# A change to a kernel

A Trainium2 kernel in raw Bass. Each change is traced through the code before it is run; then its result is given, and at the end why.

## The inputs

From the reference program:

~~~python
D_MODEL = 1024
BATCH = 1
SEQ = 1024
DEPTH = 2
DEC_BATCH = 8
DEC_SEQ = 1
PAST_LEN = 1024
PAGE_SIZE = 128
N_A_LAYERS = DEPTH // 2
N_B_LAYERS = DEPTH - N_A_LAYERS
D_RNN = D_MODEL
LRU_HEADS = 8
LRU_BLOCK = D_RNN // LRU_HEADS
LRU_CONV_W = 4
LRU_C = 8.0
N_HEADS = 16
HEAD_DIM = 64
N_KV_HEADS = 4
GROUP = N_HEADS // N_KV_HEADS
Q_WIDTH = N_HEADS * HEAD_DIM
L_CMP = 32
D_CMP = 16
CMP_HIDDEN = 128
L_SEL = 64
TOP_N = 8
WINDOW = 512
Q_BLOCK = 128
ROT_DIM = HEAD_DIM // 4
ROPE_THETA = 500000.0
N_KV_SLOTS = 4
D_FF = 3 * D_MODEL
FFN_CONV_W = 3
N_MOD = 6
EPS = 1e-6
NEG_INF = -1e30
FORCED_SCORE = 1e6
kernel_name = 'hawk_nsa_yoco_decode_step'
~~~

The reference program's inputs, by name, type and shape:

~~~text
x_prompt: float32 [1, 1024, 1024]
x_sample: float32 [8, 1, 1024]
c_prompt: float32 [1, 1024]
c_sample: float32 [8, 1024]
cache_nsa_kv: float32 [80, 128, 4, 4, 64]
page_table: int32 [8, 8]
state_nsa_win: float32 [8, 512, 2, 4, 64]
state_lru_h: float32 [1, 8, 1024]
state_lru_conv: float32 [1, 8, 3, 1024]
state_ffn_conv: float32 [2, 8, 2, 6144]
w_mod: float32 [2, 1024, 6144]
b_mod: float32 [2, 6144]
g_norm: float32 [2, 4, 1024]
w_lru_in: float32 [1, 1024, 2048]
b_lru_in: float32 [1, 2048]
w_lru_conv: float32 [1, 4, 1024]
b_lru_conv: float32 [1, 1024]
w_lru_gate: float32 [1, 2, 8, 128, 128]
b_lru_gate: float32 [1, 2, 1024]
lru_lambda: float32 [1, 1024]
w_lru_out: float32 [1, 1024, 1024]
g_kv: float32 [1024]
w_mod_kv: float32 [1024, 2048]
b_mod_kv: float32 [2048]
w_kv: float32 [1024, 1536]
pe_cmp: float32 [2, 32, 64]
w_cmp1: float32 [2, 2048, 128]
b_cmp1: float32 [2, 128]
w_cmp2: float32 [2, 128, 64]
w_nsa_qg: float32 [1, 1024, 1072]
w_nsa_out: float32 [1, 1024, 1024]
w_ffn_in: float32 [2, 1024, 6144]
w_ffn_conv: float32 [2, 3, 6144]
b_ffn_conv: float32 [2, 6144]
w_ffn_out: float32 [2, 3072, 1024]
~~~

## The kernel

This version passes the check below. Parts that the changes do not touch are left out, as marked.

~~~python
import numpy as np
import concourse.bass as bass
from concourse import mybir
F32 = mybir.dt.float32
F32R = mybir.dt.float32r
I32 = mybir.dt.int32
ALU = mybir.AluOpType
ACT = mybir.ActivationFunctionType
AXX = mybir.AxisListType.X
ds = bass.ds
P = 128
D = 1024
KT = D // P
NPR = 1024
NS = 8
TOK = NPR + NS
NCH = 3
CH = TOK // NCH
NC = 1 + NS
# ... lines 20 to 35 left out
SCALE = 0.125
# ... lines 37 to 48 left out
T_Q = T_KV + 12
T_O = T_Q + 9
T_FFN1 = T_O + 8
NW = T_FFN1 + 72
def c3(ap):
    return ap.rearrange("p (c n) -> p c n", c=NCH)
def after(eng, sem, count):
    if not (isinstance(count, int) and count <= 0):
        eng.wait_ge(sem, count)
def rolled(eng, first, last, body):
    body(first)
    if last - first == 2:
        body(first + 1)
    elif last - first > 2:
        with eng.Fori(first + 1, last) as i:
            body(i)
def build(nc, a, o):
# ... lines 66 to 84 left out
    ident = sb("ident", [P, P])
# ... lines 86 to 94 left out
    mark, dmark, pmark = misc[0:1, 3:4], misc[0:1, 4:5], misc[0:1, 5:6]
    k_new = sb("k_new", [P, 2, 2, NS])
    spots["v_new"] = at[0]
    v_new = sb("v_new", [NS, 2, 256])
# ... lines 99 to 117 left out
    X = view("X", 4, [P, KT, TOK])
# ... lines 119 to 121 left out
    OS = [view("o_lo", 2, [P, KT, TOK], F32R), view("o_hi", 3, [P, KT, TOK], F32R)]
# ... lines 123 to 125 left out
    O1 = view("O1", 1, [P, KT, TOK])
# ... lines 127 to 138 left out
    L = pack([("lu", [P, TOK + 3], F32), ("uc", [P, TOK], F32), ("hs", [P, TOK], F32), ("tr", [P, TOK], F32),
# ... lines 140 to 149 left out
    perm = kvbuf("perm", [P, P], F32, 65536)
# ... lines 151 to 168 left out
    C = pack([("w1k", [P, 16, P], F32), ("w1v", [P, 16, P], F32), ("w2", [P, 2, 64], F32), ("pe", [P, 64], F32),
# ... lines 170 to 175 left out
    OC = view("oc", 2, [P, KT, TOK])
    vall = view("vall", 0, [P, NS, PAGES, 256])
    sbuf_s = [view(f"pages{i}", 3 + i, [P, PAGES, 768]) for i in range(2)]
    skw = [view(f"kwin{i}", 3 + i, [P, 2, 512], F32, 24576) for i in range(2)]
    vwin = view("vwin", 3, [P, NS, 4, 256])
    pT = view("pT", 4, [P, 13, P])
    pnT = view("pnT", 4, [NS, 2, P], F32, 13 * 512)
    s_s = view("s_s", 4, [P, 1025], F32, 28672)
    wo_raw = view("wo_raw", 4, [P, 1024], F32, 8192)
    WO = (view("wo_hi", 4, [P, 1024], F32R, 12288), view("wo_lo", 4, [P, 1024], F32R, 16384))
# ... lines 186 to 195 left out
    (sw1k, sw2, sE, kcs, s_c, s_hm, s_smp, sg48, sgate, snm, ssum, sim_, stop_, sim2, ssel, pnew, ptab) = run_of(
        spots["rms"], spots["rms"] + 3 * 4128,
        [("sw1k", [P, 16, P], F32), ("sw2", [P, 2, 64], F32), ("sE", [NS, P], F32), ("kcs", [P, 2, 63], F32), ("s_c", [P, 64], F32),
         ("s_hm", [P, 16], F32), ("s_smp", [P, NS], F32), ("sg48", [P, 3, 16], F32), ("sgate", [P, 3], F32), ("snm", [P, 3], F32),
         ("ssum", [P, 3], F32), ("sim_", [P, 17], F32), ("stop_", [P, 8], F32), ("sim2", [P, 17], F32), ("ssel", [P, 17], F32),
         ("pnew", [P, 2, NS], F32), ("ptab", [1, NS * PAGES], I32)])
    aw0 = wbase
    vcs, qp0, qp1 = run_of(aw0 + 3776, aw0 + 16384, [("vcs", [P, NS, 256], F32), ("qpad0", [P, NS, 2, 32], F32),
                                                     ("qpad1", [P, NS, 2, 32], F32)])
    sw1v = sb("sw1v", [P, 16, P], offset=aw0 + 16384)
    qpad = [qp0, qp1]
    shid = sb("shid", [P, 2, 4, 64], offset=aw0)
    s_w = sb("s_w", [P, 513], offset=aw0 + 3776 + 2 * 8192)
    PA = nc.alloc_psum_tensor("PA", [P, NCH, 512], F32).ap()
    PB = nc.alloc_psum_tensor("PB", [P, NCH, 512], F32).ap()
    PC = nc.alloc_psum_tensor("PC", [P, 512], F32).ap()
    PD = nc.alloc_psum_tensor("PD", [P, 512], F32).ap()
    PS = [PA, PB]
    S = {}
    def sem(n):
        if n not in S:
            S[n] = nc.alloc_semaphore(n)
        return S[n]
# ... lines 219 to 228 left out
    def rows_of(pe, landed, bank, cs=csil, tiles=mt, loaded="mt_in"):
# ... lines 230 to 235 left out
    def fold_of(pe, evicted, out, rows=mr, f=fold):
# ... lines 237 to 250 left out
    def row_out(act, p, bank, rows=mr):
# ... lines 252 to 256 left out
        dst = modT[:, t:t + n, :] if isinstance(d0, int) else modT[:, ds(t, n), :]
        bias = vec[:, t:t + n] if isinstance(d0, int) else vec[:, ds(t, n)]
# ... lines 259 to 270 left out
        src = a["mw"][t:t + 2] if isinstance(p, int) else a["mw"][ds(t, 2)]
# ... lines 272 to 295 left out
    def square(act, n, k, src):
        if k >= 3:
            act.wait_ge(sem("acc_added"), 7 * (n // 2) + k - 2)
        out = sq_of(n, k)
        act.activation(c3(out) if src.ndim == 3 else out, src, ACT.Square).then_inc(sem("nsq_ready"), 1)
# ... lines 301 to 305 left out
    def warm(pe, bank, products):
        for _ in range(products):
            pe.matmul(bank[:, 0:P], ident, ident, start=True, stop=True, skip_group_check=True)
# ... lines 309 to 330 left out
    FFN_EV = {0: 24, 1: 72 + 12 + 9 + 8}
    FFN_DONE = {0: 24, 1: 149}
# ... lines 333 to 335 left out
        E0, D0, t0 = FFN_EV[l], FFN_DONE[l], (T_FFN0, T_FFN1)[l]
        act.wait_ge(sem("x_spill"), (64, 192)[l])
        def pair(c, p, mod):
            n = c * PAIRS + (p + FT * l)
            for b, u in enumerate(("ua", "ub")):
                if p == 0:
                    act.wait_ge(sem("tile_done"), c * 16 + (D0 + b + 1) - 8 * (0 if isinstance(c, int) and c == 0 else 1))
                else:
                    act.wait_ge(sem("tile_done"), c * 16 + (D0 + 2 * p + b + 1))
                if isinstance(c, int) and c == CHUNKS - 1 and p == PAIRS - 1 and b == 1:
                    continue
                after(act, sem("conv_done"), n * 2 - (1 - b))
                act.activation(c3(F[u][:, 2:2 + WIDE]), PS[(D0 + b) % 2][:, :, 0:CW], ACT.Copy).then_inc(sem("ev_act"), 1)
            if mod:
                row_out(act, c * PAIRS + (p + 12), PC)
            act.wait_ge(sem("conv_done"), n * 2 + 1)
            act.activation(F["gel"], F["za"], ACT.Gelu_apprx_tanh).then_inc(sem("gelu_ready"), 1)
        def first_sums():
            for n in range(KT):
                act.wait_ge(sem("tile_done"), D0 + 10 + n + 1)
# ... lines 356 to 366 left out
        t0 = (T_FFN0, T_FFN1)[l]
# ... lines 368 to 393 left out
                    dve.wait_ge(sem("tile_done"), c * 16 + (D0 + 2 * p + b + 1))
# ... lines 395 to 399 left out
                                      ALU.mult).then_inc(sem("ev_act"), 1)
                    dve.drain()
                else:
                    dve.wait_ge(sem("ev_act"), (c * 8 + (FFN_EV[l] + 2 * p + b + 1)))
# ... lines 404 to 447 left out
                dve.wait_ge(sem("tile_done"), c * 16 + (D0 + 10 + n + 1 if not (first == "last") else D0 + 8 + n + 1))
# ... lines 449 to 463 left out
                    dve.wait_ge(sem("tile_done"), D0 + 10 + KT)
# ... lines 465 to 482 left out
        t0 = (T_FFN0, T_FFN1)[l]
# ... lines 484 to 493 left out
                pe.wait_ge(sem("w_split"), w + b + 1)
# ... lines 495 to 497 left out
                    pe.wait_ge(sem("ev_act"), c * 8 + (E0 + 2 * p + b - 1))
# ... lines 499 to 501 left out
                pe.wait_ge(sem("w_split"), w + 1)
                pe.wait_ge(sem("g_ready"), c * PAIRS + (3 + FT * l))
                for b in range(2):
                    pe.wait_ge(sem("ev_act"), c * 8 + (E0 + b + 7))
# ... lines 506 to 519 left out
                            mm.then_inc(sem("tile_done"), 1)
# ... lines 521 to 523 left out
                pe.wait_ge(sem("w_split"), w + d + 1)
                for b in range(2):
                    if d == 0:
                        pe.wait_ge(sem("ev_act"), c * 8 + (E0 + b + 9))
# ... lines 528 to 559 left out
        use, at_use = {}, 0
# ... lines 561 to 579 left out
            act.wait_ge(sem("tile_done"), KV_DONE + n + 1)
# ... lines 581 to 583 left out
            act.activation(c3(kb[n % 2]), PS[n % 2][:, :, 0:CW], ACT.Copy).then_inc(sem("ev_act"), 1)
# ... lines 585 to 613 left out
            pe.wait_ge(sem("w_split"), T_KV + n + 1)
            pe.wait_ge(sem("ev_act"), KV_EV + n - 1)
# ... lines 616 to 625 left out
    def kv_dve(dve):
# ... lines 627 to 632 left out
            dve.wait_ge(sem("ev_act"), KV_EV + n + 1)
# ... lines 634 to 638 left out
        def used(n):
# ... lines 640 to 646 left out
            elif n in ROT:
# ... lines 648 to 651 left out
                for c in range(3):
                    u = USE[n] + c
                    dve.wait_ge(sem("aux_done"), u + 1)
                    cs = slice(c * CH, (c + 1) * CH)
# ... lines 656 to 682 left out
        dve.wait_ge(sem("tile_done"), KV_DONE + 12)
# ... lines 684 to 722 left out
                act.wait_ge(sem("tile_done"), KV_DONE + 12)
# ... lines 724 to 742 left out
            pe.wait_ge(sem("w_split"), T_Q + n + 1)
            pe.wait_ge(sem("ev_act"), Q_EV + n - 1)
# ... lines 745 to 755 left out
            act.wait_ge(sem("tile_done"), Q_DONE + n + 1)
            after(act, sem("q_scaled"), n)
            act.activation(c3(q_rows(n)), PS[n % 2][:, :, 0:CW], ACT.Copy).then_inc(sem("ev_act"), 1)
# ... lines 759 to 765 left out
            dve.wait_ge(sem("ev_act"), Q_EV + n + 1)
# ... lines 767 to 793 left out
    def stage_c_pe(pe):
# ... lines 795 to 802 left out
        pe.wait_ge(sem("ev_act"), Q_EV + 8)
        compress_pe(pe, lambda kv, m: K2[kv][:, m, :, :], [PB[:, 0, :], PB[:, 1, :]]).then_inc(sem("cmp_mm"), 1)
        pe.wait_ge(sem("b1_rows"), 1)
        for kv in range(2):
            mm = pe.matmul(PD[:, 64 + kv:65 + kv], flat(C["ct"])[:, kv * P:(kv + 1) * P], fold2[:, 0:1], start=True, stop=True,
                           skip_group_check=True)
# ... lines 809 to 811 left out
        pe.wait_ge(sem("ev_act"), Q_EV + 9)
# ... lines 813 to 883 left out
    def select_blocks(dve, im, out, top, im2, n, rows=P):
# ... lines 885 to 907 left out
    def stage_c_dve(dve):
        dve.wait_ge(sem("cmp_mm"), 4)
        for half in range(2):
            hs = slice(64 * half, 64 * half + 64)
# ... lines 912 to 919 left out
        def shifted(u):
            i = u % QT
            ps, s3 = blocks(PA[:, u % 2, :], i), blocks(pbuf[u % 2][:, 0:512], i)
            edge = slice(max(0, 8 * i - 1), seen(i))
            dve.wait_ge(sem("sc_done"), u + 1)
            if u >= 2:
                dve.wait_ge(sem("pg_ready"), u - 1)
            dve.tensor_tensor(ps[:, :, edge], ps[:, :, edge], bc(C["cadd"][:, i, edge]), ALU.add)
            dve.drain()
            dve.tensor_reduce(C["cm"], ps, AXX, ALU.max)
            dve.drain()
            dve.tensor_tensor(s3, ps, bn(C["cm"], i), ALU.subtract).then_inc(sem("cs_ready"), 1)
            dve.drain()
            dve.memset(dmark, 0.0).then_inc(sem("sc_read"), 1)
        shifted(0)
        for u in range(16):
            t, i = u // QT, u % QT
            pb = pbuf[u % 2]
            s3 = blocks(pb[:, 0:512], i)
# ... lines 939 to 944 left out
            dve.tensor_reduce(C["cs"], s3, AXX, ALU.add)
            dve.drain()
            if i == 0:
                dve.tensor_scalar(C["cs"], C["cs"], 1e-30, None, ALU.max)
# ... lines 949 to 951 left out
            dve.tensor_tensor(s3, s3, bn(C["cs"], i), ALU.mult).then_inc(sem("pc_done"), 1)
# ... lines 953 to 956 left out
            q4 = C["im0"].rearrange("p h (j q) -> p h j q", q=4)
# ... lines 958 to 992 left out
        for dst, src in ((cosT, a["cos_packed"]), (sinT, a["sin_packed"])):
# ... lines 994 to 997 left out
        for i, dst in enumerate((qpk, qsw)):
# ... lines 999 to 1046 left out
    def att_pe(pe):
# ... lines 1048 to 1052 left out
        def scores(g):
            r, t, i = BLOCKS[GROUPS[g][0]]
            after(pe, sem("max_done"), 2 * (g - 1))
            for b, k, x, n, w in runs(g, False):
                for half in range(2):
                    hs = slice(64 * half, 64 * half + 64)
# ... lines 1059 to 1124 left out
    def att_dve(dve):
        def maxima(g):
# ... lines 1127 to 1129 left out
            for half in range(2):
# ... lines 1131 to 1134 left out
                for b, k, x, n, w in runs(g, True):
                    ps, pb = PS[half][:, g % 2, n * P:(n + w) * P], ring[half][:, x * P:(x + w) * P]
                    nm = nmx[:, (2 * j + b) % 16, half:half + 1]
                    first = 3e38 if k == branch_tiles(i, b)[0] else nm
# ... lines 1139 to 1147 left out
        def copy_out(g):
            dve.wait_ge(sem("t1_done"), g + 1)
            after(dve, sem("pv_done"), g - 1)
            to, of = half_rows(g, 1)
            dve.tensor_copy(to, of).then_inc(sem("pt_even_ready"), 1)
        def add(j):
            r, t, i = BLOCKS[j]
            dve.wait_ge(sem("pv_done"), LAST_GROUP[j] + 1)
            dst = OC[:, r + 4 * t, i * P:(i + 1) * P]
            dve.tensor_tensor(dst, dst, PS[j % 2][:, 2, 0:P], ALU.add).then_inc(sem("oc_added"), 1)
# ... lines 1158 to 1169 left out
    def stage_c_pool(pool):
        for u in range(16):
# ... lines 1172 to 1179 left out
            pool.tensor_tensor(blocks(pb[:, 512:1024], i), blocks(pb[:, 0:512], i),
                               gtok[:, i, t * 8:t * 8 + 8].unsqueeze(2).broadcast_to([P, 8, seen(i)]), ALU.mult).then_inc(sem("pg_ready"), 1)
# ... lines 1182 to 1195 left out
    PG = 768
    FILL = (PAGES + 1) * 16
    def new_rows(pe, s, b, out, rhs_of):
        q = s // 2
        for t in range(2):
# ... lines 1201 to 1206 stand in the diff
        def rows(bank, c0, n, s):
            q = 32 * (s // 2)
            return bank[q:q + 32, c0:c0 + n]
        def key_rows():
            pe.wait_ge(sem("qpad_ready"), 2)
            for q in range(0, NS, 2):
                for b in range(2):
                    for s in (q, q + 1):
                        new_rows(pe, s, 1, rows(PA[:, 2, :], b, 1, s), lambda t: k_new[:, b, t, s:s + 1])
        for s in range(NS + 1):
            if s < NS:
                big = sbuf_s[s % 2]
# ... lines 1219 to 1222 left out
                for kv in range(2):
                    for m in range(16):
                        rhs = big[:, :, kv * 256 + (m % 8) * 32:kv * 256 + (m % 8) * 32 + 32].rearrange("p j (g b) -> p j g b", b=8)
                        dst = out[kv][:, :, 1:65] if m < 8 else out[kv][:, :, 0:64]
                        mm = pe.matmul(dst.rearrange("p g (j b) -> p j g b", b=8), (sw1k if kv == 0 else sw1v)[:, m, :],
                                       rhs, start=(m == 0), stop=(m == 15), skip_group_check=True)
# ... lines 1229 to 1231 left out
            if s >= 1:
# ... lines 1233 to 1235 left out
                for half in range(2):
                    pe.matmul(PC[64 * half:64 * half + 64, 0:126], sw2[:, 0, :], shid[:, 0, half:4:2, 0:63], start=True,
                              stop=True, skip_group_check=True)
                for g in range(4):
                    mm = pe.matmul(PD[0:63, g * 64:(g + 1) * 64], shid[:, 1, g, 0:63], sw2[:, 1, :], start=True, stop=True,
# ... lines 1241 to 1262 stand in the diff
                    s = 4 * half + q
                    mm = pe.matmul(PB[32 * q:32 * q + 32, 2 * half, 0:256], p_of(slice(32 * (s // 2), 32 * (s // 2) + 32)), v_of(s),
                                   start=start, stop=stop, skip_group_check=True)
            return mm
# ... lines 1267 to 1291 stand in the diff
                act.wait_ge(sem("skc_done"), s)
            for kv in range(2):
# ... lines 1294 to 1314 stand in the diff
        dve.drain()
        for b, src in enumerate((ts, QR[:, :, NPR:TOK])):
            for par in range(2):
                for t in range(2):
                    for half in range(2):
                        hs = slice(64 * half, 64 * half + 64)
                        c0 = 16 * par + 8 * t + 4 * half
                        cp = dve.tensor_copy(qpad[b][hs, par:NS:2, t, c0:c0 + 4],
                                             src[hs, 4 * t:4 * t + 4, par:NS:2].rearrange("p r s -> p s r"))
            cp.then_inc(sem("qpad_ready"), 1)
        for s in range(NS):
            dve.wait_ge(sem("skc_done"), s + 1)
            dve.tensor_copy(kcs, PC[:, 0:126].rearrange("p (t n) -> p t n", n=63))
            dve.tensor_copy(vcs[0:63, s, :], PD[0:63, 0:256]).then_inc(sem("skc_ready"), 1)
        dve.drain()
        def shifted(n, buf, w):
            dve.drain()
            dve.tensor_reduce(snm[:, n:n + 1], buf[:, 0:w], AXX, ALU.max)
            dve.drain()
            dve.tensor_scalar(snm[:, n:n + 1], snm[:, n:n + 1], -SCALE, None, ALU.mult).then_inc(sem("sneg_ready"), 1)
        def normalised(n, buf, w, gate):
            dve.wait_ge(sem("sexp_done"), n + 1)
            dve.reciprocal(ssum[:, n:n + 1], ssum[:, n:n + 1])
            dve.drain()
            return dve.tensor_scalar(buf[:, 0:w], buf[:, 0:w], ssum[:, n:n + 1], gate, ALU.mult, ALU.mult)
        dve.wait_ge(sem("ss_done"), 1)
        dve.memset(s_c[:, 63:64], 0.0)
        dve.tensor_copy(s_c[:, 0:63], PA[:, 2, 64:127])
        shifted(0, s_c, 63)
        dve.tensor_copy(s_w[:, 1:512], PB[:, 0, 1:512])
        dve.memset(s_w[:, 0:1], NEG)
        dve.tensor_copy(s_w[:, 512:513], PA[:, 2, 1:2])
        shifted(1, s_w, 513)
        dve.wait_ge(sem("sgate_mm"), 1)
        for b in range(3):
            dve.tensor_tensor(sg48[:, b, :], PD[:, 256 + b * 16:272 + b * 16], s_hm, ALU.mult)
        dve.drain()
# ... lines 1352 to 1375 stand in the diff
        dve.wait_ge(sem("sT_done"), 3)
        dve.tensor_copy(pT[:, 4:8, :].rearrange("p k n -> p (k n)"), PA[:, 1, :])
# ... lines 1378 to 1385 stand in the diff
            for half in range(2):
                hs = slice(64 * half, 64 * half + 64)
                for par in range(2):
                    x0 = 48 * par + 8 * t + 4 * half
# ... lines 1390 to 1399 stand in the diff
        sp.wait_ge(sem("oc_done"), 16)
        sp.wait_ge(sem("q_back"), 16 * 4)
        sp.dma_start(ptab, a["page_table"]).then_inc(sem("ptab_in"), 16)
        for dst, n in ((sw1k, "w1k"), (sw1v, "w1v"), (sw2, "w2"), (perm, "rowsum"), (sE, "rows"), (s_hm, "head_of_row"), (s_smp, "sample_of_row")):
            sp.dma_start(flat(dst), a[n]).then_inc(sem("smp_in"), 16)
        sp.wait_ge(sem("ptab_in"), 16)
        def pages(s, src, dst, name):
            for j in range(PAGES):
                page = sp.value_load(ptab[0:1, s * PAGES + j:s * PAGES + j + 1], min_val=0, max_val=NPHYS - 1)
                sp.dma_start(dst(j), a[src][ds(page, 1)].rearrange("o p n -> (o p) n")).then_inc(sem(name), 16)
        for s in range(NS):
# ... lines 1411 to 1413 left out
            if s >= 2:
                sp.wait_ge(sem("page_used"), s - 1)
            pages(s, "pages", lambda j: sbuf_s[s % 2][:, j, :], f"page_in{s % 2}")
            sp.dma_start(flat(skw[s % 2]), a["kwin"][s]).then_inc(sem(f"page_in{s % 2}"), 16)
# ... lines 1418 to 1420 left out
        sp.wait_ge(sem("page_used"), NS - 1)
        for s in range(NS):
            sp.dma_start(vwin[:, s, :, :].rearrange("p k n -> p (k n)"), a["vwin"][s]).then_inc(sem("vwin_in"), 16)
    @block.sync
    def _(sp):
        for dst, src in ((cT, a["cT"]), (vec, a["vec"]), (fold, a["fold"]), (ident, a["ident"])):
            sp.dma_start(dst, src).then_inc(sem("const_in"), 16)
# ... lines 1428 to 1432 left out
        def tile_load(t, b):
            after(sp, sem("w_split"), t - 1)
            src = a["w"][t] if isinstance(t, int) else a["w"][ds(t, 1)].rearrange("o p n -> (o p) n")
            sp.dma_start(w_raw[b], src).then_inc(sem(f"w_in{b}"), 16)
# ... lines 1437 to 1449 left out
        def gate_weights(j):
            after(sp, sem("gate_mm"), j * 3)
            src = a["gw"][j] if isinstance(j, int) else a["gw"][ds(j, 1)].rearrange("o p n -> (o p) n")
# ... lines 1453 to 1509 left out
        for dst, src in ((cosT, a["cos"]), (sinT, a["sin"])):
# ... lines 1511 to 1537 left out
        sp.wait_ge(sem("so_done"), 1)
        tile_load(T_O + 1, (T_O + 1) % 2)
        tile_load(T_O + 2, T_O % 2)
        sp.wait_ge(sem("tile_done"), 142)
# ... lines 1542 to 1554 left out
    def _(pool):
        def split(t, b, landed, done, into=None, raw=None):
            hi, lo = into or (w_hi[b], w_lo[b])
            raw = w_raw[b] if raw is None else raw
            pool.wait_ge(sem(f"w_in{b}"), landed)
            after(pool, sem("tile_done"), done)
            pool.tensor_tensor(hi, raw, zero.broadcast_to([P, 1024]), ALU.add)
            pool.drain()
            pool.tensor_tensor(lo, raw, hi.bitcast(F32), ALU.subtract).then_inc(sem("w_split"), 1)
# ... lines 1564 to 1572 left out
        def ffn_splits(t0, d0):
# ... lines 1574 to 1577 left out
            for i, d in enumerate((-1, 0, 2, 4)):
                split(None, (t0 + i) % 2, 16 * ((t0 + 68 + i) // 2 + 1), d0 + 88 + d)
# ... lines 1580 to 1585 left out
        pool.wait_ge(sem("w_split"), T_LRUO + 3)
        for n, done in ((3, 18), (4, 17), (5, 20), (6, 21), (7, 22)):
            split(None, n % 2, 16 * ((T_LRUO + n) // 2 + 1), done)
        ffn_splits(T_FFN0, 24)
        first_splits(T_KV, 12, 120, 1)
# ... lines 1591 to 1596 stand in the diff
        ffn_splits(T_FFN1, 149)
    @block.scalar
    def _(act):
        act.wait_ge(sem("const_in"), 16 * 4)
        act.activation(csil[:, 0:KT * NC], cT, ACT.Silu).then_inc(sem("csil_ready"), 1)
        act.wait_ge(sem("lru_prep"), 1)
        act.activation(sp2, ts[:, :, 0], ACT.Exp).then_inc(sem("exp_lam"), 1)
        def squares(n, src, ready):
            b = NB[NREG[n]]
            for k in range(KT):
                if k % 2 == 0:
                    act.wait_ge(ready[k // 2], 16)
                if k >= 2 :
                    act.wait_ge(sem("sq_used"), 4 * n + k - 1)
                act.activation(b[f"sq{k % 2}_{NREG[n]}"], src[:, k, :], ACT.Square).then_inc(sem("sq_ready"), 1)
            act.wait_ge(sem("sq_used"), 4 * n + 8)
            act.activation(c3(rms), PA[:, :, 0:CH], ACT.Sqrt, bias=deps).then_inc(sem("sqrt_done"), 1)
        def root(n):
            act.wait_ge(sem("col_sums"), n // 2 + 1)
            act.activation(rst, PA[:, 0, 0:KT + 1], ACT.Sqrt, bias=deps).then_inc(sem("sqrt_done"), 1)
            if n < 7:
                for half in range(2):
                    act.wait_ge(sem("rms_spread"), n + half)
                    act.activation(rms[:, half * 512:half * 512 + 512], PCD[half], ACT.Copy).then_inc(sem("row_out"), 1)
        def modulate(n, dst, scale, shift):
            b = NB[NREG[n]]
            for k in range(KT):
# ... lines 1624 to 1628 left out
                act.activation(h[:, 0:NPR], t[:, 0:NPR], ACT.Identity, bias=mcol(shift, k),
                               scale=mcol(scale, k)).then_inc(sem("hi_done"), 1)
        squares(0, X, [sem(f"x_in{q}") for q in range(4)])
        for b in range(4):
            act.wait_ge(sem("mod_mm"), b + 1)
            act.activation(mrow[:, b, :], PB[:, b, :] if b < 3 else PC, ACT.Copy).then_inc(sem("mod_row"), 1)
        act.wait_ge(sem("prep_done"), 1)
        modulate(0, HA, 1, 0)
        def lru_gates(j):
            act.activation(mark, deps[0:1, :], ACT.Tanh)
            row_out(act, j, PD)
            for c in range(NCH):
                act.wait_ge(sem("gate_mm"), j * 3 + c + 1)
                act.activation(mark, deps[0:1, :], ACT.Copy)
                if c == 0:
                    after(act, sem("ti_used"), j)
                cs = slice(c * CH, (c + 1) * CH)
                act.activation(L["tr"][:, cs], PC[:, 0:CH], ACT.Tanh, bias=v("b_lru_gate", j), scale=0.5)
                act.activation(L["ti"][:, cs], PD[:, 0:CH], ACT.Tanh, bias=v("b_lru_gate", j + 8),
                               scale=0.5).then_inc(sem("gate_ev"), 1)
# ... lines 1649 to 1659 left out
        def lru_tail():
            j = KT - 1
            row_out(act, j, PD)
            for c in range(NCH):
# ... lines 1664 to 1666 left out
                cs = slice(c * CH, (c + 1) * CH)
                act.activation(L["tr"][:, cs], GB[c][0], ACT.Tanh, bias=v("b_lru_gate", j), scale=0.5)
                act.activation(L["ti"][:, cs], GB[c][1], ACT.Tanh, bias=v("b_lru_gate", j + 8),
                               scale=0.5).then_inc(sem("gate_ev"), 1)
# ... lines 1671 to 1678 left out
            for c in range(NCH):
                cs = slice(c * CH, (c + 1) * CH)
                act.activation(rms[:, cs], L["tr"][:, cs], ACT.Sqrt).then_inc(sem("root_ready"), 1)
        def lru_y(j):
            act.drain()
            act.wait_ge(sem("tile_done"), j * 2 + 1)
            act.activation(mark, deps[0:1, :], ACT.Copy)
            act.activation(c3(kslice(Y, j)), PA[:, :, 0:CH], ACT.Gelu_apprx_tanh, bias=v("b_lru_in", j)).then_inc(sem("ev_act"), 1)
        def lru_u(j):
            act.drain()
            act.wait_ge(sem("tile_done"), j * 2 + 2)
            act.activation(mark, deps[0:1, :], ACT.Copy)
            act.activation(c3(L["lu"][:, 3:3 + TOK]), PB[:, :, 0:CH], ACT.Identity,
                           bias=v("b_lru_in", j + 8)).then_inc(sem("ev_act"), 1)
            act.drain()
            after(act, sem("u_used"), j)
            act.activation(L["uc"], L["lu"][:, 3:3 + TOK], ACT.Identity, bias=v("b_lru_conv", j),
                           scale=v("w_lru_conv", j + 24)).then_inc(sem("z_ready"), 1)
# ... lines 1697 to 1710 left out
        act.activation(WX[1][0], w_raw[0], ACT.Copy).then_inc(sem("wx_hi"), 1)
        row_out(act, 8, PC)
        for n in range(KT):
            act.wait_ge(sem("tile_done"), 16 + n + 1)
            square(act, 1, n, PS[n % 2][:, :, 0:CH])
            act.activation(c3(O1[:, n, :]), PS[n % 2][:, :, 0:CH], ACT.Copy).then_inc(sem("ev_act"), 1)
# ... lines 1717 to 1721 left out
        for k in range(KT):
            act.wait_ge(sem("sum_out"), CHUNKS * 8 - 8 + k + 1)
            square(act, 3, k, O0[:, k, :])
# ... lines 1725 to 1727 left out
        q_act(act)
        stage_c_act(act)
        for n in ("kwin", "vwin", "lst", "fst0", "fst1"):
            act.dma_start(o[n], a[n]).then_inc(sem("out_copy"), 16)
        att_act(act)
# ... lines 1733 to 1740 stand in the diff
        for k in range(KT):
            act.wait_ge(sem("sum_out"), 48 + CHUNKS * 8 - 8 + k + 1)
            square(act, 7, k, O0[:, k, :])
        root(7)
    @block.tensor
    def _(pe):
        def sums(n):
            for k in range(KT):
                pe.wait_ge(sem("sq_ready"), 4 * n + k + 1)
                b = NB[NREG[n]][f"sq{k % 2}_{NREG[n]}"]
                for c in range(NCH):
                    mm = pe.matmul(PA[:, c, 0:CH], ones, b[:, c * CH:(c + 1) * CH], start=(k == 0), stop=(k == KT - 1))
                mm.then_inc(sem("sq_used"), 1)
        def tile(t, ws, ps, acts, K=KT, kw=P, off=0, h0=None, between=None, hs="h_ready", width=CH, freed=None):
            whi, wlo = (w_hi[ws], w_lo[ws]) if isinstance(ws, int) else ws
            for k in range(K):
                if h0 is not None:
                    pe.wait_ge(sem(hs), h0 + k + 1)
                w0 = k * kw + off
                for n, (w, x) in enumerate(((whi, acts[0]), (whi, acts[1]), (wlo, acts[0]))):
                    for c in range(NCH):
                        mm = pe.matmul(PS[ps][:, c, 0:width], w[:, w0:w0 + P], x[:, k, c * width:(c + 1) * width],
                                       start=(k == 0 and n == 0), stop=(k == K - 1 and n == 2))
                if freed and k < K - 1:
                    mm.then_inc(sem(freed), 1)
                if between and k >= KT - NCH:
                    between(k - (KT - NCH))
            mm.then_inc(sem("tile_done"), 1)
# ... lines 1769 to 1771 left out
        for b in range(4):
            pe.wait_ge(sem(f"mw_in{b}"), 16)
            bank = PB[:, b, :] if b < 3 else PC
# ... lines 1775 to 1785 left out
        def norm_tiles(t, p0, hn, evicted, n):
            r = NREG[n]
            root = NB[r][f"t0_{r}"]
            for b in range(2):
                pe.wait_ge(sem("w_split"), t + b + 1)
                after(pe, sem("ev_act"), evicted + b)
            def terms(b, k, pairs, first, last):
                for i, (w, x) in enumerate(pairs):
                    for c in range(NCH):
                        mm = pe.matmul(PS[(p0 + b) % 2][:, c, 0:CW], w[(t + b) % 2][:, k * P:(k + 1) * P],
                                       x[:, k, c * CW:(c + 1) * CW], start=(first and i == 0), stop=last)
                return mm
# ... lines 1798 to 1828 left out
        def first_tiles(t, p0, hn, evicted):
            pe.wait_ge(sem("edge_hi"), hn)
            for part in range(2):
                if part:
                    pe.wait_ge(sem("edge_lo"), hn)
                for b in range(2):
# ... lines 1835 to 1837 left out
                    whi, wlo = w_hi[(t + b) % 2], w_lo[(t + b) % 2]
# ... lines 1839 to 1854 left out
        def gate_chunk(j, c):
# ... lines 1856 to 1864 left out
            pe.matmul(PD[:, 0:CH], L["gw"][:, P:2 * P], x, start=True, stop=True).then_inc(sem("gate_mm"), 1)
        def lru_pair(j):
            for b in range(2):
                pe.wait_ge(sem("w_split"), j * 2 + b + 1)
                after(pe, sem("ev_act"), j * 2 + b - 1)
                if b and (not isinstance(j, int) or j > 1):
                    pe.wait_ge(sem("md_add"), j - 1)
                first = isinstance(j, int) and j == 0
# ... lines 1873 to 1885 left out
        pe.wait_ge(sem("w_split"), T_LRUO + 1)
        pe.wait_ge(sem("ev_act"), 2 * KT)
# ... lines 1888 to 1905 left out
        fold_of(pe, 8, PD[:, P:P + 2 * NC])
        pe.wait_ge(sem("w_split"), T_LRUO + 2)
        for k in range(7):
            out_terms(1, k)
        rows_of(pe, 16 * 9, PC)
        for c in range(NCH):
            pe.wait_ge(sem("s_ready"), KT + c)
            for n in range(2):
# ... lines 1914 to 1927 stand in the diff
            tile(None, WX[1] if n == 2 else n % 2, n % 2, SS)
            if n == 2:
                pe.wait_ge(sem("md_add"), 8)
            if n < 5:
                pe.wait_ge(sem("md_ev"), 8 + n - 1)
                rows_of(pe, 16 * (9 + n - 1), PC)
            if n < 6:
                fold_of(pe, 8 + n - 1, PD[:, 2 * (n - 2) * NC:2 * (n - 1) * NC])
        stats(pe, 1, (sem("ev_act"), 24))
        ffn_pe(pe, tile, norm_tiles, 0)
        stats(pe, 3, (sem("sum_out"), CHUNKS * 8))
        kv_pe(pe, tile, norm_tiles, first_tiles)
        q_pe(pe, tile)
# ... lines 1941 to 1947 stand in the diff
    @block.vector
    def _(dve):
        dve.memset(deps, D * EPS)
        dve.memset(one, 1.0).then_inc(sem("one_ready"), 1)
        dve.memset(csil[:, KT * NC:96], 0.0).then_inc(sem("csil_ready"), 1)
# ... lines 1953 to 1991 left out
        def modulate(n, src, dst, scale, shift):
# ... lines 1993 to 1998 left out
            dve.memset(dmark, 0.0).then_inc(sem("prep_done"), 1)
# ... lines 2000 to 2018 left out
        def residual(r, n, src, gate, scale=None, shift=None):
# ... lines 2020 to 2027 left out
            rows = rms[:, 0:NPR] if n < 7 else flat(PB[:, 0:2, :])
# ... lines 2029 to 2098 left out
        def lru_state(j):
            q, am, hs = L["lq"], L["am"], L["hs"]
# ... lines 2101 to 2115 left out
        def lru_tail():
            j = KT - 1
            tr, ti, q, am, uc, hs = (L[n] for n in ("tr", "ti", "lq", "am", "uc", "hs"))
            for c in range(NCH):
                cs = slice(c * CH, (c + 1) * CH)
# ... lines 2121 to 2130 left out
            for c in range(NCH):
                cs = slice(c * CH, (c + 1) * CH)
# ... lines 2133 to 2155 left out
        pair = PB[:, 2, CH:CH + 2 * NC]
# ... lines 2157 to 2214 left out
def _constants():
    a = {"ident": np.eye(P, dtype=np.float32)}
    perm = np.zeros((P, P), np.float32)
# ... lines 2218 to 2337 left out
~~~

## The check

Each version is built for the chip and then run in the instruction-level simulator with its race detector on. The run must end, and the outputs must be finite and agree with the reference within bounds. A version can fail by a data race, a semaphore race, a deadlock, NaN or inf, wrong values, a read of memory that it has not written, or a refusal by the build. The simulator fills memory that was never written with NaN and refuses most reads of bytes that still belong to an earlier tile.

## Change 1, to the kernel above

~~~diff
--- before.py
+++ after.py
@@ -1201,6 +1201,8 @@
             mm = pe.matmul(out, qpad[b][:, s, t, :], rhs_of(t), start=(s % 2 == 0 and t == 0), stop=(s % 2 == 1 and t == 1),
                            skip_group_check=True)
         return mm
+    def turned(q, c):
+        return (q + c + 1) % 4
     def smp_pe(pe):
         pe.wait_ge(sem("oc_added"), 64)
         pe.wait_ge(sem("smp_in"), 16 * 7)
@@ -1241,22 +1243,26 @@
                                    skip_group_check=True)
                 mm.then_inc(sem("skc_done"), 1)
             if s < NS:
-                for c in range(2):
-                    new_rows(pe, s, 1, rows(PA[:, c, :], 0, 512, s), lambda t: big[:, 4 * c:4 * c + 4, 512 + t * P:512 + (t + 1) * P])
-                new_rows(pe, s, 1, rows(PB[:, 0, :], 0, 512, s), lambda t: skw[s % 2][:, t, :]).then_inc(sem("page_used"), 1)
+                for t in range(2):
+                    keys = [(PB[:, 0, :], s // 2, skw[s % 2][:, t, :])]
+                    keys += [(PA[:, c, :], turned(s // 2, c), big[:, 4 * c:4 * c + 4, 512 + t * P:512 + (t + 1) * P]) for c in range(2)]
+                    for bank, q, rhs in keys:
+                        mm = pe.matmul(bank[32 * q:32 * q + 32, :], qpad[1][:, s, t, :], rhs, start=(s % 2 == 0 and t == 0),
+                                       stop=(s % 2 == 1 and t == 1), skip_group_check=True)
+                mm.then_inc(sem("page_used"), 1)
             if s >= 1:
                 pe.wait_ge(sem("skc_ready"), s)
                 mm = new_rows(pe, s - 1, 0, rows(PA[:, 2, :], 64, 63, s - 1), lambda t: kcs[:, t, :])
         mm.then_inc(sem("ss_done"), 1)
         pe.matmul(PD[:, 256:304], sE, gsmp, start=True, stop=True, skip_group_check=True).then_inc(sem("sgate_mm"), 1)
         pe.wait_ge(sem("pc_ready"), 1)
-        pe.matmul(PC[:, 0:64], perm, s_c, start=True, stop=True).then_inc(sem("simp_mm"), 1)
+        pe.matmul(PD[:, 384:448], perm, s_c, start=True, stop=True, skip_group_check=True).then_inc(sem("simp_mm"), 1)
         pe.wait_ge(sem("sp_ready"), 1)
-        pe.transpose(PD[0:64, 0:P], s_c, ident).then_inc(sem("sT_done"), 1)
-        pe.wait_ge(sem("sp_ready"), 2)
         for k in range(4):
             mm = pe.transpose(PC[:, k * P:(k + 1) * P], s_w[:, k * P:(k + 1) * P], ident)
         pe.transpose(PB[0:NS, 1, P:2 * P], pnew[:, 1, :], ident).then_inc(sem("sT_done"), 1)
+        pe.wait_ge(sem("sp_ready"), 2)
+        pe.transpose(PD[0:64, 0:P], s_c, ident).then_inc(sem("sT_done"), 1)
         def value_rows(k, p_of, v_of, start, stop):
             for half in range(2):
                 for q in range(4):
@@ -1267,25 +1273,49 @@
         pe.wait_ge(sem("pT_early"), 1)
         pe.wait_ge(sem("vwin_in"), 16 * NS)
         for k in range(4):
-            value_rows(k, lambda cs: pT[:, 8 + k, cs], lambda s: vwin[:, s, k, :], k == 0, False)
-        value_rows(0, lambda cs: pT[0:63, 12, cs], lambda s: vcs[0:63, s, :], False, False)
-        value_rows(1, lambda cs: pnT[:, 1, cs], lambda s: v_new[0:NS, 1, :], False, False)
+            mm = value_rows(k, lambda cs: pT[:, 8 + k, cs], lambda s: vwin[:, s, k, :], k == 0, False)
+        mm.then_inc(sem("vwin_used"), 1)
         pe.wait_ge(sem("sp_ready"), 3)
         for k in range(8):
             pe.transpose(PA[:, k // 4, (k % 4) * P:(k % 4 + 1) * P], s_s[:, k * P:(k + 1) * P], ident)
         pe.transpose(PB[0:NS, 1, 0:P], pnew[:, 0, :], ident).then_inc(sem("sT_done"), 1)
+        pe.wait_ge(sem("pT_early"), 2)
+        value_rows(0, lambda cs: pT[0:63, 12, cs], lambda s: vcs[0:63, s, :], False, False)
+        value_rows(1, lambda cs: pnT[:, 1, cs], lambda s: v_new[0:NS, 1, :], False, False)
         pe.wait_ge(sem("vall_in"), 16 * NS * PAGES)
         pe.wait_ge(sem("pT_half"), 1)
         pe.wait_ge(sem("pT_ready"), 1)
         for k in range(PAGES):
             value_rows(k, lambda cs: pT[:, k, cs], lambda s: vall[:, s, k, :], False, False)
         value_rows(0, lambda cs: pnT[:, 0, cs], lambda s: v_new[0:NS, 0, :], False, True).then_inc(sem("so_mm"), 1)
-        pe.wait_ge(sem("so_rows"), 1)
-        for n in range(4):
-            mm = pe.transpose(PC[:, n * P:(n + 1) * P], s_w[:, n * P:(n + 1) * P], ident)
-        mm.then_inc(sem("so_done"), 1)
-        warm(pe, PA[:, 2, :], 15)
+    def out_first(pe):
+        whi, wlo = WO
+        def terms(k, c):
+            for n, (w, x) in enumerate(((whi, OS[1]), (whi, OS[0]), (wlo, OS[1]))):
+                mm = pe.matmul(PA[:, c, 0:CH], w[:, k * P:(k + 1) * P], x[:, k, c * CH:(c + 1) * CH],
+                               start=(k == 0 and n == 0), stop=(k == KT - 1 and n == 2))
+            return mm
+        pe.wait_ge(sem("w_split"), T_O + 1)
+        pe.wait_ge(sem("ev_act"), 92)
+        for k in range(KT):
+            pe.wait_ge(sem("o_ready"), k + 1)
+            for c in range(2):
+                terms(k, c)
+            if k == 1:
+                pe.wait_ge(sem("so_rows"), 1)
+                for n in range(4):
+                    mm = pe.transpose(PC[:, n * P:(n + 1) * P], s_w[:, n * P:(n + 1) * P], ident)
+                mm.then_inc(sem("so_done"), 1)
+        pe.wait_ge(sem("o_ready"), KT + 1)
+        for k in range(KT):
+            mm = terms(k, 2)
+        mm.then_inc(sem("tile_done"), 1)
     def smp_act(act):
+        def keys_out(q):
+            act.wait_ge(sem("page_used"), 2 * q + 2)
+            for c in range(2):
+                p = 32 * turned(q, c)
+                act.activation(s_s[32 * q:32 * q + 32, c * 512:(c + 1) * 512], PA[p:p + 32, c, :], ACT.Copy).then_inc(sem("keys_out"), 1)
         for s in range(NS):
             act.wait_ge(sem("shid_done"), s + 1)
             if s:
@@ -1294,21 +1324,26 @@
                 gl = act.activation(shid[:, kv, :, 0:63], hidden(PB[:, 1 + kv, :]), ACT.Gelu_apprx_tanh,
                                     bias=C["b1c"][:, kv:kv + 1])
             gl.then_inc(sem("shid_ready"), 1)
+            if s >= 2 and s % 2 == 0:
+                keys_out(s // 2 - 1)
+        keys_out(NS // 2 - 1)
         for n, (buf, w) in enumerate(((s_c, 63), (s_w, 513), (s_s, 1025))):
             if n == 2:
-                act.wait_ge(sem("sT_done"), 2)
-                act.activation(pT[0:64, 12, :], PD[0:64, 0:P], ACT.Copy)
+                act.wait_ge(sem("sT_done"), 1)
                 act.activation(pT[:, 8:12, :].rearrange("p k n -> p (k n)"), PC, ACT.Copy)
                 act.activation(pnT[:, 1, :], PB[0:NS, 1, P:2 * P], ACT.Copy).then_inc(sem("pT_early"), 1)
+                act.wait_ge(sem("sT_done"), 2)
+                act.activation(pT[0:64, 12, :], PD[0:64, 0:P], ACT.Copy).then_inc(sem("pT_early"), 1)
             act.wait_ge(sem("sneg_ready"), n + 1)
-            act.activation(buf[:, 0:w], buf[:, 0:w], ACT.Exp, bias=snm[:, n:n + 1], scale=SCALE,
+            act.activation(buf[:, 0:w], buf[:, 0:w], ACT.Exp, bias=snm[:, n:n + 1], scale=SCALE if n < 2 else -1.0,
                            accum_out=ssum[:, n:n + 1]).then_inc(sem("sexp_done"), 1)
         act.wait_ge(sem("sT_done"), 3)
         act.activation(pT[:, 0:4, :].rearrange("p k n -> p (k n)"), PA[:, 0, :], ACT.Copy).then_inc(sem("pT_half"), 1)
+        act.wait_ge(sem("vwin_used"), 1)
         for k in range(KT):
-            if k == 0:
-                act.wait_ge(sem("so_copied"), 1)
-            act.activation(OS[1][:, k, :], OC[:, k, :], ACT.Copy).then_inc(sem("o_hi"), 1)
+            act.activation(OS[1][:, k, 0:NPR], OC[:, k, 0:NPR], ACT.Copy).then_inc(sem("o_hi"), 1)
+        act.wait_ge(sem("so_copied"), 1)
+        act.activation(OS[1][:, :, NPR:TOK], OC[:, :, NPR:TOK], ACT.Copy).then_inc(sem("o_hi"), 1)
     def smp_dve(dve):
         for b in range(2):
             dve.memset(flat(qpad[b]), 0.0)
@@ -1352,24 +1387,30 @@
         dve.tensor_reduce(sgate, sg48, AXX, ALU.add)
         dve.drain()
         normalised(0, s_c, 63, 1.0).then_inc(sem("pc_ready"), 1)
+        normalised(1, s_w, 513, sgate[:, 2:3])
+        dve.drain()
+        dve.tensor_scalar(pnew[:, 1, :], s_smp, s_w[:, 512:513], None, ALU.mult).then_inc(sem("sp_ready"), 1)
         dve.wait_ge(sem("simp_mm"), 1)
         dve.tensor_scalar(s_c[:, 0:63], s_c[:, 0:63], sgate[:, 0:1], None, ALU.mult).then_inc(sem("sp_ready"), 1)
-        q4 = PC[:, 0:64].rearrange("p (j q) -> p j q", q=4)
+        q4 = PD[:, 384:448].rearrange("p (j q) -> p j q", q=4)
         dve.tensor_reduce(sim_[:, 0:16], q4, AXX, ALU.add)
         dve.drain()
         dve.tensor_tensor(sim_[:, 1:16], sim_[:, 1:16], q4[:, 0:15, 3], ALU.add)
         dve.drain()
         dve.memset(sim_[:, 0:1], FORCED)
         dve.memset(sim_[:, 15:17], FORCED)
-        normalised(1, s_w, 513, sgate[:, 2:3])
-        dve.drain()
-        dve.tensor_scalar(pnew[:, 1, :], s_smp, s_w[:, 512:513], None, ALU.mult).then_inc(sem("sp_ready"), 1)
+        dve.tensor_scalar(s_s[:, 1024:1025], PA[:, 2, 0:1], -SCALE, None, ALU.mult)
+        dve.tensor_scalar(snm[:, 2:3], PA[:, 2, 0:1], -SCALE, None, ALU.mult)
+        dve.drain()
         select_blocks(dve, sim_.unsqueeze(1), ssel.unsqueeze(1), stop_.unsqueeze(1), sim2.unsqueeze(1), 1)
         dve.drain()
-        dve.tensor_tensor(s_s[:, 0:1024].rearrange("p (j k) -> p j k", k=64), PA[:, 0:2, :].rearrange("p c (j k) -> p (c j) k", k=64),
-                          ssel[:, 0:16].unsqueeze(2).broadcast_to([P, 16, 64]), ALU.add)
-        dve.tensor_copy(s_s[:, 1024:1025], PA[:, 2, 0:1])
-        shifted(2, s_s, 1025)
+        dve.wait_ge(sem("keys_out"), NS)
+        dve.memset(dmark, 0.0)
+        s3 = s_s[:, 0:1024].rearrange("p (j k) -> p j k", k=64)
+        dve.tensor_tensor_reduce(s3, s3, ssel[:, 0:16].unsqueeze(2).broadcast_to([P, 16, 64]), -SCALE, snm[:, 2:3], ALU.add, ALU.min,
+                                 snm[:, 2:3])
+        dve.drain()
+        dve.memset(dmark, 0.0).then_inc(sem("sneg_ready"), 1)
         normalised(2, s_s, 1025, sgate[:, 1:2])
         dve.drain()
         dve.tensor_scalar(pnew[:, 0, :], s_smp, s_s[:, 1024:1025], None, ALU.mult).then_inc(sem("sp_ready"), 1)
@@ -1378,8 +1419,19 @@
         dve.tensor_copy(pnT[:, 0, :], PB[0:NS, 1, 0:P])
         dve.drain()
         dve.memset(dmark, 0.0).then_inc(sem("pT_ready"), 1)
+        def low(k, cols):
+            src = OC[:, :, cols] if k is None else OC[:, k, cols]
+            hi = OS[1][:, :, cols] if k is None else OS[1][:, k, cols]
+            dst = OS[0][:, :, cols] if k is None else OS[0][:, k, cols]
+            dve.tensor_tensor(dst, src, hi.bitcast(F32), ALU.subtract).then_inc(sem("o_ready"), 1)
+        for k in range(5):
+            dve.wait_ge(sem("o_hi"), k + 1)
+            low(k, slice(0, NPR))
         dve.wait_ge(sem("so_mm"), 1)
         dve.tensor_copy(s_w[:, 0:512].rearrange("p (a n) -> p a n", n=256), PB[:, 0:3:2, 0:256]).then_inc(sem("so_rows"), 1)
+        for k in range(5, KT):
+            dve.wait_ge(sem("o_hi"), k + 1)
+            low(k, slice(0, NPR))
         dve.wait_ge(sem("so_done"), 1)
         rows4 = PC.rearrange("p (a t s x) -> p a t s x", a=2, t=2, s=2)
         for t in range(2):
@@ -1390,10 +1442,9 @@
                     dst = OC[hs, 4 * t:4 * t + 4, NPR + par:TOK:2].rearrange("p r (a s) -> p a s r", a=2)
                     cp = dve.tensor_copy(dst, rows4[hs, :, t, :, x0:x0 + 4])
         cp.then_inc(sem("so_copied"), 1)
-        dve.drain()
-        for k in range(KT):
-            dve.wait_ge(sem("o_hi"), k + 1)
-            dve.tensor_tensor(OS[0][:, k, :], OC[:, k, :], OS[1][:, k, :].bitcast(F32), ALU.subtract).then_inc(sem("o_ready"), 1)
+        dve.wait_ge(sem("o_hi"), KT + 1)
+        dve.drain()
+        low(None, slice(NPR, TOK))
         dve.drain()
     def smp_sp(sp):
         sp.wait_ge(sem("sel_ready"), 4)
@@ -1591,6 +1642,7 @@
         splits(T_Q, 9, 132)
         stage_c_pool(pool)
         att_pool(pool)
+        pool.wait_ge(sem("sp_ready"), 3)
         split(None, T_O % 2, 16 * (T_O // 2 + 1), 140, WO, wo_raw)
         for i in range(1, 8):
             split(None, (T_O + i) % 2, 16 * ((T_O + i) // 2 + 1), 140 + i, None)
@@ -1733,8 +1785,8 @@
         smp_act(act)
         for n in range(KT):
             act.wait_ge(sem("tile_done"), 141 + n + 1)
-            square(act, 5, n, PS[(141 + n) % 2][:, :, 0:CH])
-            act.activation(c3(O1[:, n, :]), PS[(141 + n) % 2][:, :, 0:CH], ACT.Copy).then_inc(sem("ev_act"), 1)
+            square(act, 5, n, PS[n % 2][:, :, 0:CH])
+            act.activation(c3(O1[:, n, :]), PS[n % 2][:, :, 0:CH], ACT.Copy).then_inc(sem("ev_act"), 1)
         root(5)
         norm_act(act, 6, 16, 10)
         ffn_act(act, 1)
@@ -1914,14 +1966,11 @@
                 mm = out_terms(n, KT - 1, [c])
                 if c == NCH - 1:
                     mm.then_inc(sem("tile_done"), 1)
-        def project(t0, p0, ev0, acts, n, ready):
-            def pair(i):
-                for b in range(2):
-                    pe.wait_ge(sem("w_split"), i * 2 + t0 + b + 1)
-                    after(pe, sem("ev_act"), i * 2 + ev0 + b - 1)
-                    first = isinstance(i, int) and b == 0
-                    tile(None, WO if first else (t0 + b) % 2, (p0 + b) % 2, acts, h0=0 if first else None, hs=ready)
-            rolled(pe, 0, n // 2, pair)
+        def out_rest(pe):
+            for n in range(1, KT):
+                pe.wait_ge(sem("w_split"), T_O + n + 1)
+                pe.wait_ge(sem("ev_act"), 93 + n - 1)
+                tile(None, (T_O + n) % 2, n % 2, [OS[1], OS[0]])
         for n in range(2, KT):
             pe.wait_ge(sem("w_split"), T_LRUO + n + 1)
             pe.wait_ge(sem("ev_act"), 16 + n - 1)
@@ -1941,7 +1990,8 @@
         stage_c_pe(pe)
         att_pe(pe)
         smp_pe(pe)
-        project(T_O, 141, 93, [OS[1], OS[0]], KT, "o_ready")
+        out_first(pe)
+        out_rest(pe)
         stats(pe, 5, (sem("ev_act"), 101))
         ffn_pe(pe, tile, norm_tiles, 1)
         stats(pe, 7, (sem("sum_out"), 48 + CHUNKS * 8))
~~~

### Trace

1. The diff, hunk by hunk.
- `turned(q, c)`: new helper that rotates the PSUM quadrant.
- Key loop in `smp_pe`: `t` is now outermost. Banks PB[0], PA[0] and PA[1], the latter two at turned quadrants; `page_used`.
- After the loop: the importance product moves from PC[:, 0:64] to PD[:, 384:448]. The window transposes (PC, PB[1]) now follow `sp_ready` 1, and the `s_c` transpose to PD[0:64, 0:P] follows `sp_ready` 2.
- Value products: new `vwin_used`; compressed and new-window terms wait for `pT_early` 2.
- `out_first` replaces the first projection tile, with the `so_done` transposes inside it. `warm` goes.
- `smp_act`: `keys_out` copies PA to `s_s`; exp scale is -1.0 for n=2; the `o_hi` copies are split at NPR.
- `smp_dve`: reordered, `tensor_tensor_reduce` for `s_s`, `low` for the residue.
- Pool: extra wait on `sp_ready` 3.
- Projection evictions use `PS[n % 2]`; `out_rest` replaces `project`.

2. Key rows. For s=0,1 (pair 0), PB[0] uses quadrant 0, PA[0] quadrant 1 and PA[1] quadrant 2. For pair 2: 2, 3, 0. For pair 3: 3, 0, 1. Every bank gets each quadrant once. `start` is true at even s, t=0, and clears only that bank and quadrant, so the interleaving of three banks loses no partial sum. `page_used` sits on the last matmul, and the Trainium skill's TensorE page says matmuls complete in program order, so the page is fully read when it fires.

3. `keys_out`. At s=2 ACT waits `page_used` 2, which PE gives at the end of s=1. It reads PA[32:64, 0] into `s_s[0:32, 0:512]`, undoing the turn. Could PE be writing PA[0] meanwhile? Pair 1 goes to quadrant 2, and the skill's PSUM page says different quadrants of one bank do not collide. The final call waits for 8. Eight increments equal `dve.wait_ge(sem("keys_out"), NS)`.

4. Does an early write of `s_s` hit live pages? `sbuf_s[1]` takes 8*768*4 = 24576 bytes of slot 4 and `skw[1]` ends at 28672. `s_s` starts at 28672 and takes 4100 bytes, ending at 32772 inside the 33024-byte slot. No overlap.

5. Selected-score arithmetic. `s_s[:, 1024]` becomes -SCALE times the new key's score, and snm is seeded with the same value. The reduce writes -SCALE*(score+mask) and takes the minimum, so snm = -SCALE*max. `scale=... -1.0` with bias snm gives exp(SCALE*(x - max)). A masked block holds a huge positive number, gets exp 0 and cannot be the minimum. The drain and the `dmark` memset precede `sneg_ready` 3. The values agree.

6. Semaphore order through the softmax. DVE: `pc_ready`, window normalised (`sexp_done` 2, no dependence on PE), `sp_ready` 1, wait `simp_mm`, gate `s_c`, `sp_ready` 2. PE: `simp_mm`, then window transposes, `sT_done` 1, wait `sp_ready` 2, `s_c` transpose, `sT_done` 2. ACT: `sT_done` 1, `pT_early` 1, `sT_done` 2, `pT_early` 2, then `sneg_ready` 3. No cycle. `s_c` is rescaled only after the product read it.

7. What is in bank PD during this? PE wrote it at 384:448. DVE signals with `dve.tensor_scalar(s_c[:, 0:63], ... sgate[:, 0:1] ...).then_inc(sem("sp_ready"), 1)`, the second increment. Only after that does it read `q4 = PD[:, 384:448]`: first the `tensor_reduce`, then the `tensor_tensor` with `q4[:, 0:15, 3]`. On `sp_ready` 2 PE runs `pe.transpose(PD[0:64, 0:P], s_c, ident)`. Is anything between them? PE's only later DVE-sourced waits here are `sp_ready` 3 and beyond. PE's five preceding transposes delay it but order nothing.

8. So a TensorE write to PD, quadrants 0 and 1, and two VectorE reads of PD over all quadrants are unordered. The columns are disjoint (0:128 against 384:448), but the PSUM page states that the same bank and quadrant collide even at disjoint columns, and that the hardware does not stall. ACT's copy of PD[0:64, 0:P] after `sT_done` 2 is unordered with the same reads too. Before the change q4 lay in PC and the PC transposes waited for `sp_ready` 2, raised after those reads.

9. Value products. ACT overwrites slot 3 (`o_hi` over `vwin`) only after `vwin_used` 1, on the last window product. `value_rows` starts each bank and quadrant at k=0, and PB[1] transposes in between touch another bank. The later terms have `pT_early` 2 and 1.

10. Output residue. `o_lo` and OC share slot 2, so `low` works in place. It waits `o_hi` k+1, after ACT read that row. The last eight columns are written by `so_copied`, read by ACT (`o_hi` 9), then reduced (`o_ready` 9).

11. `out_first`. Chunks 0 and 1 end at column 688, below 1024, so rows k need only `o_ready` k+1. At k=1 PE waits `so_rows`, which DVE gives after five `low` calls and `so_mm`, already issued. DVE then does rows 5 to 7 and waits `so_done`. No cycle. Chunk 2 waits `o_ready` 9, and 8+1 increments exist.

12. `out_rest`: n=1 waits `ev_act` 93 and writes PB; n=2 waits 94, tile 0 evicted from PA. ACT reads `PS[n % 2]`, matching. `stats` receives count 101, all eight evicted. The Pool wait on `sp_ready` 3 has a producer that needs nothing from Pool.

13. Weighing. Values, counts and slot bytes hold. The one fault is the PD bank: transpose against `q4` reads with no edge between. Overlap in time is possible rather than certain, as PE first runs five transposes. If only byte overlap or actual overlap in time counts, the version would pass. The expected result is a PSUM bank conflict reported as a race.

Verdict before the run: it fails with a data race (chance of passing: 41 in 100).

### Result

The version failed with a data race.

~~~text
PsumBankConflict: PSUM bank conflict (core 0): PE WRITE(PD) and the earlier DVE READ(PD) both use PSUM bank 7, partitions 0-31, and nothing orders them: the earlier instruction is DVE instruction #2965 and engine PE is only synchronized with DVE instructions through #2964.
Prior Instruction I-32153 : DVE TensorReduce out=[dt.float32@sim__211_set:[[17, 128], [1, 16]]] in=[dt.float32@PD_set+384:[[512, 128], [4, 16], [1, 4]]] op=AluOpType.add axis=AxisListType.X 
Current Instruction I-21044 :  PE Matmult wait:S[sp_ready]>=2 out=[dt.float32@PD_set:[[512, 64], [1, 128]]] in=[dt.float32@ident_57_set:[[128, 128], [1, 128]], dt.float32@s_c_204_set:[[64, 128], [1, 64]]] start_tensor_calc=True stop_tensor_calc=True is_transpose=True tile_size=(128, 64) tile_position=(0, 0)  update:S[sT_done]++1
~~~

## Trying a fix

Steps 7 and 8 found it: DVE #2965 is the `TensorReduce` of `PD_set+384`, and `sp_ready` 2 covers only #2964, the `s_c` scaling. The repair can raise that count after the last `q4` read, which covers ACT's later copy too.

~~~diff
--- before.py
+++ after.py
@@ -1392,9 +1392,9 @@
         dve.tensor_scalar(pnew[:, 1, :], s_smp, s_w[:, 512:513], None, ALU.mult).then_inc(sem("sp_ready"), 1)
         dve.wait_ge(sem("simp_mm"), 1)
-        dve.tensor_scalar(s_c[:, 0:63], s_c[:, 0:63], sgate[:, 0:1], None, ALU.mult).then_inc(sem("sp_ready"), 1)
+        dve.tensor_scalar(s_c[:, 0:63], s_c[:, 0:63], sgate[:, 0:1], None, ALU.mult)
         q4 = PD[:, 384:448].rearrange("p (j q) -> p j q", q=4)
         dve.tensor_reduce(sim_[:, 0:16], q4, AXX, ALU.add)
         dve.drain()
-        dve.tensor_tensor(sim_[:, 1:16], sim_[:, 1:16], q4[:, 0:15, 3], ALU.add)
+        dve.tensor_tensor(sim_[:, 1:16], sim_[:, 1:16], q4[:, 0:15, 3], ALU.add).then_inc(sem("sp_ready"), 1)
         dve.drain()
         dve.memset(sim_[:, 0:1], FORCED)
~~~

The drain between the two `q4` reads completes the scaling and the reduce; the increment then rides on the last read, so PE's transpose and ACT's copy follow all three. The count stays 2, and the delayed DVE operations need nothing from PE or ACT beyond `simp_mm`, so no cycle appears. The remaining risk is a later fault in `keys_out`, `low` or `out_first` that this conflict hid; their printed waits appear sufficient. Chance of passing: 80 in 100.

The patched version passed the check.

The run confirms that no bank conflict and no later fault shows in the check once the second `sp_ready` follows the last `q4` read; it was not run on a chip. The patch cures the fault. The `s_c` transpose gives up its possible overlap with both `q4` reads, while the window transposes stay early on `sp_ready` 1. Another place to mend is the transpose's wait, on a separate semaphore raised at that last read.

## Why change 1 failed

The deciding rule, from the Trainium skill's PSUM page and applied by the check, is bank × quadrant, not address: disjoint columns do not help. Before the change, the `s_c` transpose wrote a bank that did not hold `q4`, and the transposes into `PC` waited for the increment raised after the `q4` reads.

The fault can also occur on a chip: the PSUM page gives `PSUM_COLLISION` and wrong read data when the two overlap in time. Whether they would, behind five transposes, is not run.

The trace in hindsight. Step 7 decided it, naming the very pair in the message, and step 8 gave the right rule and what protected the old order. Step 13's doubt, whether only actual overlap counts, is settled for the checker: missing order is enough. Step 8 also named ACT's copy of `PD[0:64, 0:P]` against the `q4` reads. The message does not reach that pair, and the patched version orders it as well, since the copy waits for the transpose. Step 4's slot placement rests on the left-out body of `view`, and step 5 assumes the meaning of `tensor_tensor_reduce`, which no printed line defines.

To carry over. When a PSUM result moves to another bank and semaphore increments are swapped, check for each later access by another engine to the same bank × quadrant, a write or a read, whether a wait orders it after the last read there, directly or through other waits, even where columns are disjoint.
